# A change to a kernel

A Trainium2 kernel in raw Bass. Each change is traced through the code before it is run; then its result is given, and at the end why.

## The inputs

From the reference program:

~~~python
D_MODEL = 1024
BATCH = 1
SEQ = 256
DEPTH = 2
CHUNK = 64
HEAD_DIM = 64
SWA_HEADS = 8
SWA_KV_HEADS = 2
SWA_GROUP = SWA_HEADS // SWA_KV_HEADS
SWA_WINDOW = 128
SWA_WIN_CHUNKS = (SWA_WINDOW + CHUNK - 1) // CHUNK
RWKV_HEADS = 4
RWKV_W_RANK = 64
RWKV_A_RANK = 64
RWKV_G_RANK = 128
RWKV_GN_EPS = 64e-5
FOX_HEADS = 4
FOX_BLOCK = 128
DSA_HEADS = 4
IDX_HEADS = 4
IDX_DIM = 64
DSA_TOPK_MAX = 256
DSA_BLOCK = 128
D_FF = 2816
N_EXPERTS = 8
TOP_K = 2
D_FF_EXPERT = 1408
N_DENSE = (DEPTH + 1) // 2
N_MOE = DEPTH // 2
N_BRANCHES = 4
DN_ALPHA = (2 * DEPTH) ** 0.25
DN_BETA = (8 * DEPTH) ** -0.25
LN_EPS = 1e-5
ATTN_SCALE = HEAD_DIM ** -0.5
IDX_SCALE = IDX_DIM ** -0.5
IDX_W_SCALE = IDX_HEADS ** -0.5
SWA_Q = SWA_HEADS * HEAD_DIM
SWA_KV = SWA_KV_HEADS * HEAD_DIM
RWKV_W = RWKV_HEADS * HEAD_DIM
FOX_W = FOX_HEADS * HEAD_DIM
DSA_W = DSA_HEADS * HEAD_DIM
MIX_WIDTHS = (SWA_Q, RWKV_W, FOX_W, DSA_W)
MIX_WIDTH = SWA_Q + RWKV_W + FOX_W + DSA_W
D_IN = sum(IN_GROUPS)
def setup_inputs(seed=0):
    out = dict(first_inputs(seed))
    for name, value in second_inputs(seed + 1).items():
        if name != "x":
            out[name + "_2"] = value
    return out
def setup_inputs(seed=0):
    import zlib
    import numpy as np
    out = dict(_drawn_inputs(seed))
    spreads = {}
    factors = {'swa_sinks': 8.0,
     'rwkv_w_up': 8.0,
     'rwkv_a0': 7.995,
     'rwkv_k_k': 8.0,
     'rwkv_k_a': 3.975,
     'rwkv_gn_g': 4.98,
     'rwkv_gn_b': 7.933,
     'gate_bias': 3.769,
     'router_b': 4.769,
     'b_mod_2': 2.89,
     'norm_mix_2': 8.0,
     'moba_q_norm_2': 8.0,
     'moba_k_norm_2': 8.0,
     'moba_out_norm_2': 8.0,
     'diff_q_norm_2': 8.0,
     'diff_k_norm_2': 8.0,
     'diff_lambda_2': 4.545,
     'diff_subln_2': 8.0,
     'norm_ffn_2': 7.114}
    for name, (base, spread) in spreads.items():
        noise = np.random.default_rng([zlib.crc32(name.encode()), seed]).standard_normal(out[name].shape)
        drawn = base * np.exp(spread * noise) if base else spread * noise
        out[name] = __import__('jax').numpy.asarray(drawn.astype(out[name].dtype))
    for name, factor in factors.items():
        out[name] = (out[name] * factor).astype(out[name].dtype)
    return out
~~~

## The kernel

This version passes the check below. Parts that the changes do not touch are left out, as marked.

~~~python
from contextlib import ExitStack, contextmanager
import math
import numpy as np
import concourse.bass as bass
from concourse import mybir
F32 = mybir.dt.float32
U32 = mybir.dt.uint32
I32 = mybir.dt.int32
ALU = mybir.AluOpType
ACT = mybir.ActivationFunctionType
AX = mybir.AxisListType.X
P = 128
D = 1024
KT = D // P
SEQ = 256
NT = SEQ // P
DEPTH = 2
# ... lines 18 to 20 left out
FF = 1408
UNIT_FF = 256
FT = FF // P
STEPS = (FT + 1) // 2
FFN_STEPS = 2 * FF // UNIT_FF
# ... lines 26 to 31 left out
X_SLOTS, AHEAD = 11, 6
BEFORE_MOE = DEPTH * (13 + 16 + 4) + 3 * FFN_STEPS
# ... lines 34 to 48 left out
ROPE_HALF = 8
ROPE_THETA = 500000.0
SLOTS = 6
SLOT = 2048
UNIT = 256
# ... lines 54 to 59 stand in the diff
MOD_UNITS = 6 * D // UNIT
PARAMS = [("mu", 8), ("w0", 2), ("a0", 2), ("k_k", 2), ("k_a", 2), ("r_k", 2), ("gn_g", 2), ("gn_b", 2),
# ... lines 62 to 65 left out
N_PAR = sum(n for _, n in PARAMS)
# ... lines 67 to 86 left out
    def ready(self, kind, *key, back=0):
        value, looped = self.known.value[(kind, key)] if self.known else (1, False)
        if looped:
            step = self.known.per_turn[kind]
            return self.sem(kind), self.turn * step + (value + self.credit(kind) - back * step)
        return self.sem(kind), value
    @contextmanager
    def turns(self, eng, n, inner=None):
        before = dict(self.count)
# ... lines 96 to 107 left out
def build(nc, a, out, known):
    with ExitStack() as ctx:
        S = Signals(nc, ctx, known)
        made, ready = S.made, S.ready
        def sb(name, shape, dt=F32):
            return ctx.enter_context(nc.sbuf_tensor(name, shape, dt))
        ring = sb("ring", [P, SLOTS, SLOT])
        x = sb("x", [P, NT, D])
        xT = sb("xT", [P, KT, SEQ])
        oT = sb("oT", [P, 10, SEQ])
# ... lines 118 to 126 left out
        ident = sb("ident", [P, P])
# ... lines 128 to 140 left out
        trig_sin = sb("trig_sin", [P, NT, 2, ROPE_HALF])
        trig_cos = sb("trig_cos", [P, NT, ROPE_HALF])
        ARENA = 27700
        arena = sb("arena", [P, ARENA])
        psum = ctx.enter_context(nc.psum_tensor("psum", [P, 8, 512], F32))
        top = [0]
        def view(*shape, parts=P, at=None):
            n = int(np.prod(shape))
            o = top[0] if at is None else at
            if at is None:
                top[0] += n
            assert o + n <= ARENA, (o, n)
            v = arena[0:parts, o:o + n]
            names = "abcde"[:len(shape)]
            if len(shape) > 1:
                v = v.rearrange("p (%s) -> p %s" % (" ".join(names), " ".join(names)),
                                **{k: s for k, s in zip(names, shape)})
            return v
# ... lines 159 to 182 left out
        assert top[0] <= gate_at, top[0]
        par_rows = view(DEPTH, P, at=ARENA - DEPTH * P)
        zb = view(4, KT, SEQ, at=gate_at)
        top[0] = branch_end
        fox_t = view(4, SEQ)
        score, picked, part = view(NT, SEQ), view(2, SEQ), view(SEQ)
# ... lines 189 to 191 left out
        assert top[0] <= gate_at - 5 * D, top[0]
        wb_first = view(5, D, at=gate_at - 5 * D)
        top[0] = 0
        wb_last = view(5, D)
# ... lines 196 to 203 stand in the diff
        onehot, ranked, assigned = view(NT, 2, N_EXP), view(NT, 2, N_EXP), view(NT, N_EXP)
        rank, over, code = [view(NT, 2) for _ in range(3)]
        most, rounds, rounds_i = view(2), view(2), view(2).bitcast(I32)
        xsil, other = view(3, 256), view(WIDE)
        assert top[0] <= 8192
        top[0] = 8192 + 672
        hT, hx, acc, scatterT = view(FT, WIDE), view(2, 3, 256), view(NT, D), view(3, SEQ)
        assert top[0] <= ARENA - 3 * SLOT - MOD_UNITS * UNIT + NT * D
        top[0] = ARENA - 3 * SLOT - MOD_UNITS * UNIT + 2 * NT * D
        x_slots = [view(SLOT) for _ in range(X_SLOTS - SLOTS - 2)]
        gather, scatter = view(NT, WIDE), view(NT, WIDE)
        number_i = scatter[:, 0, :].bitcast(I32)
        x_slots = ([ring[:, (i + BEFORE_MOE) % SLOTS, :] for i in range(SLOTS)] + [oT[:, 0:8, :].rearrange("p a b -> p (a b)"),
                                                            xT[:].rearrange("p a b -> p (a b)")] + x_slots)
# ... lines 218 to 239 left out
        top[0] = 2560
# ... lines 241 to 243 left out
        ang = view(4, NT * ROPE_HALF)
# ... lines 245 to 253 left out
        mod_rows, mod_turned = view(6, 256, at=top[0] - 2048 - 256), view(P, at=top[0] - 512 - 256)
        assert top[0] <= ARENA - 3 * SLOT - MOD_UNITS * UNIT, top[0]
        top[0] = ARENA - 3 * SLOT - MOD_UNITS * UNIT
# ... lines 257 to 262 left out
        modw = view(3, SLOT, at=mod_at)
# ... lines 264 to 280 left out
        def unit_list(segment):
            kind, l = segment
            if kind == "in":
                w = kview(a["w_in"][l])
                for i in RWKV_IN + FILL_IN:
                    c = units1[i]
                    if c is None:
                        yield ("in", l, i), [(0, 64, w[:, :, IN_DSA + 256:IN_DSA + 320]),
                                             (64, 64, w[:, :, IN_DSA + 640:IN_DSA + 704]),
                                             (128, 64, w[:, :, IN_DSA + 320:IN_DSA + 384]),
                                             (192, 4, w[:, :, IN_DSA + 704:IN_DSA + 708]),
                                             (196, 4, w[:, :, IN_FOX + 768:IN_FOX + 772])]
                    else:
                        yield ("in", l, i), [(0, 256, w[:, :, c:c + 256])]
            elif kind == "gate":
                w = kview(a["w_in"][l])
                for cp in range(4):
                    for b in range(4):
                        c = IN_GATE + b * D + cp * 256
                        yield ("gate", l, cp, b), [(0, 256, w[:, :, c:c + 256])]
            elif kind in ("out", "out2"):
                w = kview(a["w_out" if kind == "out" else "w_out_2"][l])
                for k in range(4):
                    yield (kind, l, k), [(None, D, w[:, 2 * k:2 * k + 2, :])]
            elif kind == "in2":
                w = kview(a["w_in_2"][l])
                for i in ORDER2:
                    yield ("in2", l, i), [(0, 256, w[:, :, UNIT * i:UNIT * i + 256])]
        def dense_units(name, w1, w3, w2):
            for s in range(FFN_STEPS):
                yield (name, "w1", s), [(0, UNIT_FF, kview(w1)[:, :, s * UNIT_FF:(s + 1) * UNIT_FF])]
                yield (name, "w3", s), [(0, UNIT_FF, kview(w3)[:, :, s * UNIT_FF:(s + 1) * UNIT_FF])]
                yield (name, "w2", s), [(None, D, kview(w2)[:, 2 * s:2 * s + 2, :])]
        def expert_units():
            ks = [a[n][0].rearrange("e (k p) c -> p e k c", p=P) for n in ("exp_w1", "exp_w3")]
            fs = a["exp_w2"][0].rearrange("e (f p) d -> p e f d", p=P)
            for q in range(SETS):
# ... lines 318 to 325 left out
                for d in range(2):
                    for j in range(FT):
                        yield ("w2", q, d, j), [(1, 0, 512, fs[:, es_, j, 512 * d:512 * d + 512])]
        x_units = list(expert_units())
        x_place = {key: u for u, (key, _) in enumerate(x_units)}
        assert len(x_units) % X_SLOTS == 0
        def x_dmas(u):
            return SET * len(x_units[u][1])
        def x_landed(u, turn):
            mine = range(u % X_SLOTS, len(x_units), X_SLOTS)
            return turn * (16 * sum(x_dmas(v) for v in mine)) + 16 * sum(x_dmas(v) for v in mine if v <= u)
        segments = []
        for l in range(DEPTH):
            segments += [("in", l), ("gate", l), ("out", l), ("ffn1", l) if l == 0 else ("moe", l)]
        for l in range(DEPTH):
            segments += [("in2", l), ("out2", l), ("ffn2", l)]
        def dense_weights(seg, l):
# ... lines 343 to 348 stand in the diff
                n[0] += 1
                return (n[0] - 1) % SLOTS
            return take
        def barrier_of(eng):
            n = [0]
            def come():
                n[0] += 1
                eng.drain()
                eng.sem_inc(S.sem("phase_over"), 1)
                eng.wait_ge(S.sem("phase_over"), 4 * n[0])
# ... lines 359 to 363 left out
        def _(sp):
# ... lines 365 to 368 left out
            def load(unit, parts):
                slot = take()
                if len(order) >= SLOTS:
                    sp.wait_ge(*ready("pe_job", "unit", *order[-SLOTS][0]))
                for c0, n, src in parts:
# ... lines 374 to 378 left out
                    sp.dma_start(dst, src).then_inc(*made("slot%d" % slot, "unit", *unit, by=16))
                order.append((unit, 0))
            for seg, l in segments:
# ... lines 382 to 384 left out
                elif seg == "moe":
                    def load_expert_unit(u):
                        slot = x_slots[u % X_SLOTS]
# ... lines 388 to 393 left out
                    for u in range(AHEAD):
                        sp.wait_ge(*ready("pe_job", "unit", *order[u - SLOTS][0]))
# ... lines 396 to 400 left out
                    with S.turns(sp, n_rounds):
                        for u in range(AHEAD, n + AHEAD):
                            if u >= X_SLOTS:
                                sp.wait_ge(*ready("x_pe", "unit", *x_units[u - X_SLOTS][0]))
                            else:
                                sp.wait_ge(*ready("x_pe", "unit", *x_units[u - X_SLOTS + n][0], back=1))
# ... lines 407 to 414 left out
            for t in range(NT):
                sp.wait_ge(*ready("dve", "acc", "ffn2", DEPTH - 1, t))
# ... lines 417 to 419 left out
        def _(pool):
            barrier = barrier_of(pool)
            def step(ins, *key):
                ins.then_inc(*made("pool", *key))
                pool.wait_ge(S.sem("pool"), S.count["pool"])
# ... lines 425 to 428 left out
            pool.affine_select(out=ident[:], in_=ident[:], compare_op=ALU.not_equal, fill=1.0, base=0,
                               pattern=[[-1, P]], channel_multiplier=1).then_inc(*made("pool", "ident"))
# ... lines 431 to 468 left out
            def fetch_modulation(l):
                w_mod = kview(a["w_mod_2"][l])
                for j in range(MOD_UNITS):
                    if j >= 3:
                        pool.wait_ge(*ready("dve", "mod", l, j - 3))
                    pool.dma_start(modw[:, j % 3, :].rearrange("p (k c) -> p k c", k=KT),
                                   w_mod[:, :, j * UNIT:(j + 1) * UNIT]).then_inc(*made("modw%d" % (j % 3), l, j, by=16))
# ... lines 476 to 482 left out
            def turn_tables(l):
                pool.wait_ge(*ready("act", "trig"))
                for i, name in enumerate(("moba_q", "moba_k", "diff_q", "diff_k")):
                    pool.dma_start(turn_g[:, i].rearrange("p a b -> p (a b)"),
                                   a[HEAD_GAINS[name]][l][0:2 * ROPE_HALF].rearrange("(o d) -> o d", o=1)
                                   .broadcast_to([P, 2 * ROPE_HALF])).then_inc(*made("turn_g", l, by=16))
                pool.dma_start(lam_rows[:].rearrange("p i d -> p (i d)"),
                               a["diff_lambda_2"][l].rearrange("i d -> (i d)").rearrange("(o d) -> o d", o=1)
                               .broadcast_to([P, 256])).then_inc(*made("lam_rows", l, by=16))
# ... lines 492 to 528 left out
        def _(act):
            barrier = barrier_of(act)
            def step(ins, *key):
                ins.then_inc(*made("act", *key))
            def two(v):
                return v.rearrange("p (a b) -> p a b", a=2)
            def dma(dst, src):
                act.dma_start(dst, src).then_inc(*made("param", by=16))
            def load_rows(l, g, b, *key):
                for i, r in enumerate((g, b)):
# ... lines 539 to 549 stand in the diff
                                  .rearrange("o c (s f) -> o (c s) f", f=P)).then_inc(*made("mod_turned", l, by=16))
            def transposed(tag, t):
                act.wait_ge(*ready("pe_job", "xt", *tag, t))
                for j in range(2):
# ... lines 554 to 564 stand in the diff
                def xstep(ins, *key):
                    ins.then_inc(*made("x_act", *key))
                def keep_tokens(q):
                    for k in range(0, KT, 2):
                        act.wait_ge(*ready("x_pe", "gather", q, k))
                        xstep(act.copy(xgT[:, k, :], psum[:, 6, 0:WIDE]), "xg", q, k)
                def gate_block(q, c):
                    n = 256 if c < BLOCKS - 1 else P
                    act.wait_ge(*ready("x_pe", "h3", q, c))
# ... lines 574 to 577 left out
                    xstep(act.activation(xsil[:, :, 0:n], psum[:, 3 * (c % 2):3 * (c % 2) + 3, 0:n], ACT.Silu),
                          "silu", q, c)
                def keep_block(q, c):
                    n = min(2, FT - 2 * c)
                    act.wait_ge(*ready("x_pe", "turned", q, c))
# ... lines 583 to 615 left out
            def fill(l, n, banks):
                for _ in range(n):
                    j = filled[0] % FILLS
                    filled[0] += 1
                    bank = psum[:, banks[j % len(banks)], :]
# ... lines 621 to 670 left out
            def turned(l, i):
# ... lines 672 to 675 left out
            def load_params():
                act.wait_ge(*ready("slot2", "unit", "in", 0, 5))
# ... lines 678 to 707 left out
            for l in range(DEPTH):
# ... lines 709 to 772 left out
                step(act.activation(sq[:], psum[:, 5, :].rearrange("p (a b) -> p a b", a=2), ACT.Sqrt,
                                    bias=eps[:, 1:2], scale=1.0 / HD), "gn", l)
# ... lines 775 to 779 left out
                step(act.activation(fox_t[0:4, 1, :], fox_t[0:4, 1, :], ACT.Exp, scale=-1.0), "fox_exp", l)
# ... lines 781 to 786 left out
                fill(l, G[8], (0, 1))
                act.wait_ge(*ready("act", "filled", l, FILLS - 1))
# ... lines 789 to 794 stand in the diff
                transposed(("f1", l), 0)
                act.wait_ge(*ready("dve", "ln", "ln1", l, NT - 1))
                load_rows(l, a["ln_g"][l, 1], a["ln_b"][l, 1], "ln2", l)
                transposed(("f1", l), 1)
# ... lines 799 to 809 stand in the diff
                    experts()
# ... lines 811 to 817 left out
            def row_sum(which, l, t):
                act.wait_ge(*(ready("dve", "res", l, t) if which == "ffn" else ready("dve", "ln", "ln2", 1, t) if l == 0
                              else ready("dve", "acc", "ffn2", 0, t)))
# ... lines 821 to 823 left out
                step(act.activation(sd[:, t:t + 1], ss16[:, t:t + 1], ACT.Sqrt, bias=eps[:, 2:3],
                                    scale=1.0 / D), "rms", which, l, t)
            def modulate(which, l, t):
                i = 0 if which == "mix" else 1
                act.wait_ge(*ready("dve", "mod_ready", l))
                act.wait_ge(*ready("pe_job", "xt", which, l, t))
# ... lines 830 to 892 left out
            def keep_outs(l, p):
                act.wait_ge(*ready("pe_job", "ot2", l, p))
                step(act.activation(oT8[:, p, :], psum[:, 2, 0:SEQ], ACT.Copy,
                                    scale=prm(l, "moba_out" if p < 4 else "diff_sub")), "oT2", l, p)
# ... lines 897 to 991 left out
        def _(pe):
            barrier = barrier_of(pe)
            take = slot_of()
            def job(ins, *key):
                ins.then_inc(*made("pe_job", *key))
            def unit(*key):
                slot = take()
                pe.wait_ge(*ready("slot%d" % slot, "unit", *key))
                return ring[:, slot, :]
            def used(*key):
                S.also("pe_job", "unit", *key)
            def turn(src, tag, t, made_by=None):
                if made_by is not None:
                    pe.wait_ge(*ready("dve", *made_by, t))
                for k in range(KT):
                    ins = pe.transpose(psum[:, 2 * t + k // 4, (k % 4) * P:(k % 4) * P + P],
                                       src[:, t, k * P:k * P + P], ident[:])
                job(ins, "xt", *tag, t)
            def turn_scaled(which, l, t):
# ... lines 1011 to 1016 left out
                job(ins, "xt", which, l, t)
# ... lines 1018 to 1037 stand in the diff
                job(ins, "mod_columns", l)
            def spread(l):
# ... lines 1040 to 1049 left out
            def fill(l, n, banks):
                for _ in range(n):
                    j = filled[0] % FILLS
                    filled[0] += 1
                    bank = banks[j % len(banks)]
                    if bank in fill_in:
                        pe.wait_ge(*ready("act", "filled", l, fill_in[bank]))
# ... lines 1057 to 1061 left out
                    elif key in (("in", l, 2), ("in", l, 11)):
                        n_tok = P if key[2] == 2 else HD + 8
                        channel_tile(psum[:, bank, 0:256], w, 0, P)
                        for t in range(NT):
                            ins = token_tile(psum[:, bank, 256 + t * n_tok:256 + (t + 1) * n_tok], w, P, n_tok, t)
                    else:
                        for i in range(2):
                            ins = channel_tile(psum[:, bank, i * 256:i * 256 + 256], w, i * P, P)
                    job(ins, "fill", l, j)
                    used(*key)
                    fill_in[bank] = j
            filled, fill_in = [0], {}
            def channel_tile(dst, w, c0, m, act_t=xT):
                for k in range(KT):
                    ins = pe.matmul(dst, w[:, k * 256 + c0:k * 256 + c0 + m], act_t[:, k, :],
                                    start=(k == 0), stop=(k == KT - 1))
                return ins
            def token_tile(dst, w, c0, n, t, act_t=xT):
                for k in range(KT):
# ... lines 1081 to 1140 stand in the diff
                pe.matmul(psum[:, 5, 0:8], before[:], assigned[:, 0, :], start=True, stop=True)
                pe.matmul(psum[:, 5, 8:16], ones[:], assigned[:, 0, :], start=True, stop=False)
# ... lines 1143 to 1167 left out
                def spread_unit(key, k0, o, n):
                    slot = xunit(*key)
# ... lines 1170 to 1213 left out
                def down_unit(q, d, j):
# ... lines 1215 to 1220 left out
                    slot = xunit("w2", q, d, j)
# ... lines 1222 to 1444 left out
            for l in range(DEPTH):
                if l == 0:
                    pe.wait_ge(*ready("pool", "ident"))
                first = []
                for t in range(NT):
# ... lines 1450 to 1452 left out
                    pe.wait_ge(*ready("act", "xt", "b1", l, t))
# ... lines 1454 to 1643 left out
                def normalised(t):
                    turn(x, ("f1", l), t, ("ln", "ln1", l))
                    pe.wait_ge(*ready("act", "xt", "f1", l, t))
# ... lines 1647 to 1658 left out
            for l in range(DEPTH):
# ... lines 1660 to 1663 left out
                first = []
# ... lines 1665 to 1748 left out
        def _(dve):
            barrier = barrier_of(dve)
            def step(ins, *key):
                ins.then_inc(*made("dve", *key))
                dve.wait_ge(S.sem("dve"), S.count["dve"])
# ... lines 1754 to 1757 left out
            def free(ins, *key):
                ins.then_inc(*made("dve", *key))
            def two(v):
                return v.rearrange("p (a b) -> p a b", a=2)
            def norm_sums(src, t, *key):
                for h in range(2):
                    free(dve.bn_stats(stat[:, t, h, :], src[:, t, h * 512:h * 512 + 512]))
                dve.wait_ge(S.sem("dve"), S.count["dve"])
                step(dve.bn_aggr(mv[:, t, :], stat[:, t, :, :].rearrange("p h s -> p (h s)")), "var", *key, t)
            def norm_rows(src, t, *key):
                dve.wait_ge(*ready("act", "sd", *key, t))
                step(dve.reciprocal(rs[:, t:t + 1], sd[:, t:t + 1]))
                step(dve.scalar_tensor_tensor(out=x[:, t, :], in0=src[:, t, :], scalar=mv[:, t, 0:1],
                                              in1=rows[:, 0, :], op0=ALU.subtract, op1=ALU.mult))
                step(dve.scalar_tensor_tensor(out=x[:, t, :], in0=x[:, t, :], scalar=rs[:, t:t + 1],
                                              in1=rows[:, 1, :], op0=ALU.mult, op1=ALU.add), "ln", *key, t)
            def mod_columns(l, bank):
                dve.wait_ge(*ready("pe_job", "mod_columns", l))
                step(dve.tensor_tensor(modcol[:, l, :], psum[:, bank, 0:48], prm(l, "b_mod", 0, 48), ALU.add))
                for i, name in enumerate(("norm_mix", "norm_ffn")):
# ... lines 1778 to 1808 stand in the diff
                for h in range(2):
                    xh = x[:, t, h * 512:h * 512 + 512]
                    ys = psum[:, 4 + 2 * t + h, :]
                    if seg == "ffn1":
# ... lines 1813 to 1818 left out
            def experts():
                dve.wait_ge(*ready("pool", "numbers"))
                step(dve.tensor_tensor(onehot[:], number[:, 0:N_EXP].unsqueeze(1).unsqueeze(1)
                                       .broadcast_to([P, NT, 2, N_EXP]),
# ... lines 1823 to 1863 left out
                def gate_block(q, c):
                    n, o = (256, 256) if c < BLOCKS - 1 else (P, P)
                    dve.wait_ge(*ready("x_act", "silu", q, c))
                    dve.wait_ge(*ready("x_pe", "h3", q, c))
                    if c >= 2:
                        dve.wait_ge(*ready("x_pe", "turned", q, c - 2))
# ... lines 1870 to 1899 left out
            def angles():
                step(dve.tensor_copy(ang[:, 0, 0:NT], pos[:]))
                for t in range(NT):
                    step(dve.tensor_scalar(ang[:, 1, t * 8:t * 8 + 8], invf[:], ang[:, 0, t:t + 1], None, ALU.mult))
                for dst, quarter in ((1, 0.0), (2, 0.25)):
                    src = ang[:, 1, :] if dst == 1 else ang[:, 0, :]
                    if dst == 1:
                        step(dve.tensor_copy(ang[:, 0, :], ang[:, 1, :]))
                        src = ang[:, 0, :]
                    step(dve.tensor_scalar(ang[:, dst, :], src, 1.0 / (2 * math.pi), quarter, ALU.mult, ALU.add))
                    step(dve.tensor_copy(angi, ang[:, dst, :]))
                    step(dve.tensor_copy(angw[:, 0, :], angi))
                    step(dve.tensor_scalar(ang[:, dst, :], angw[:, 0, :], -TWO_PI_A, None, ALU.mult))
                    step(dve.tensor_tensor(ang[:, dst, :], ang[:, dst, :], src, ALU.add))
                    for cst in (TWO_PI_B, TWO_PI_C):
                        step(dve.scalar_tensor_tensor(out=ang[:, dst, :], in0=angw[:, 0, :], scalar=-cst,
                                                      in1=ang[:, dst, :], op0=ALU.mult, op1=ALU.add))
                    if dst == 2:
                        step(dve.tensor_scalar(ang[:, dst, :], ang[:, dst, :], math.pi / 2, None, ALU.add))
                    step(dve.tensor_scalar(angw[:, 1, :], ang[:, dst, :], math.pi, -2 * math.pi, ALU.is_gt, ALU.mult))
                    step(dve.tensor_tensor(ang[:, dst, :], ang[:, dst, :], angw[:, 1, :], ALU.add))
                    step(dve.tensor_scalar(angw[:, 1, :], ang[:, dst, :], -math.pi, 2 * math.pi, ALU.is_lt, ALU.mult))
                    step(dve.tensor_tensor(ang[:, dst, :], ang[:, dst, :], angw[:, 1, :], ALU.add))
                    step(dve.tensor_scalar(ang[:, dst, :], ang[:, dst, :], PI_IN, -PI_IN, ALU.min, ALU.max), "angles")
# ... lines 1924 to 2060 left out
            for l in range(DEPTH):
# ... lines 2062 to 2169 left out
                for qt, (k0, nk) in enumerate(KEYS):
                    dve.wait_ge(*ready("pe_job", "idx", l, qt))
                    for h2 in range(2):
                        for h in range(2):
# ... lines 2174 to 2177 left out
                            if h2 + h:
                                step(dve.tensor_tensor(score[:, qt, 0:nk], score[:, qt, 0:nk], part[:, 0:nk], ALU.add))
# ... lines 2180 to 2182 left out
                for c in range(KT):
                    dve.wait_ge(*ready("act", "sig", l, c))
                    dve.wait_ge(*ready("pe_job", "branch", l, c))
                    for b in range(2):
                        step(dve.tensor_tensor(two(prod[:, c % 2, b, :]), zb[:, 2 * b:2 * b + 2, c, :],
                                               two(psum[:, 4 + 2 * (c % 2) + b, :]), ALU.mult), "prod", l, c)
                    step(dve.tensor_tensor(prod[:, c % 2, 0, :], prod[:, c % 2, 0, :], prod[:, c % 2, 1, :], ALU.add))
# ... lines 2190 to 2195 stand in the diff
                        xs = x[:, t, h * 512:h * 512 + 512]
                        step(dve.scalar_tensor_tensor(out=xs, in0=xs, scalar=ALPHA, in1=psum[:, 4 + 2 * t + h, :],
# ... lines 2198 to 2203 left out
                if l == 1:
# ... lines 2205 to 2207 left out
                    step(dve.tensor_tensor(logit[:], psum[:, 4, 0:16].rearrange("p (t e) -> p t e", t=NT),
                                           router_b[:].unsqueeze(1).broadcast_to([P, NT, N_EXP]), ALU.add),
# ... lines 2210 to 2214 left out
                    step(dve.tensor_tensor(e2, top8[:, :, 1], top8[:, :, 0], ALU.subtract), "router_gap")
                    dve.wait_ge(*ready("act", "router_exp"))
                    step(dve.tensor_scalar(wts[:, :, 0], e2, 1.0, None, ALU.add))
# ... lines 2218 to 2224 stand in the diff
                        add_dense("ffn1", 0, t)
                        norm_sums(x, t, "ln2", 0)
# ... lines 2227 to 2229 left out
            def scaled(which, l, t):
                dve.wait_ge(*ready("act", "rms", which, l, t))
                step(dve.reciprocal(rs[:, t:t + 1], sd[:, t:t + 1]))
                step(dve.tensor_scalar(diag[:, t, :], ident[:], rs[:, t:t + 1], None, ALU.mult), "diag", which, l, t)
            def modulate(which, l, t):
                i = 0 if which == "mix" else 1
                dve.wait_ge(*ready("pe_job", "xt", which, l, t))
                for k in range(4):
                    free(dve.tensor_scalar(xT[:, k, t * P:t * P + P], psum[:, 2 * t, k * P:k * P + P],
# ... lines 2239 to 2350 left out
def kernel(**inputs):
# ... lines 2352 to 2354 left out
    _, known = program(arrays, None, bacc)
    nc, _ = program(arrays, known, bacc)
    r = run(nc, [arrays], core_ids=[0])
    return r.results[0]["out_0"]
~~~

## The check

Each version is built for the chip and then run in the instruction-level simulator with its race detector on. The run must end, and the outputs must be finite and agree with the reference within bounds. A version can fail by a data race, a semaphore race, a deadlock, NaN or inf, wrong values, a read of memory that it has not written, or a refusal by the build. The simulator fills memory that was never written with NaN and refuses most reads of bytes that still belong to an earlier tile.

## Change 1, to the kernel above

~~~diff
--- before.py
+++ after.py
@@ -54,6 +54,7 @@
 RWKV_IN = (3, 4, 5, 6)
 FILL_IN = (10, 11, 12, 7, 8, 9, 0, 1, 2)
 FILLS = len(FILL_IN) + 16
+FIRST_BANK, PAIR_BANK, SIDE_BANK, LAST_BANK = 2, 3, 0, 1
 MOD_HOME = {("ffn1", 0): 0, ("ffn2", 0): 1}
 PACK = 3 * P
 KEYS = [(0, P), (P, SEQ)]
@@ -196,8 +197,11 @@
         prod = view(2, 2, 512)
         mergedT = view(KT, SEQ, at=10 * D)
         top[0] = 0
-        sil = view(2, 512)
-        gT = view(3, 512)
+        gT = view(2, 512)
+        wsum1, wsum2, wsum4 = view(4, UNIT_FF), view(4, UNIT_FF), view(4, UNIT_FF)
+        part, hh, hidden = view(UNIT_FF), view(4, UNIT_FF), view(NT, UNIT_FF)
+        assert top[0] <= 8192
+        xsum = oT[:, 0:8, :].rearrange("p a b -> p (a b)").rearrange("p (i k t) -> p i k t", i=4, k=4)
         top[0] = 0
         xgT, yb = view(KT, WIDE), view(2, 3, 512)
         number, before = view(WIDE), view(P)
@@ -343,6 +347,15 @@
             if seg == "ffn1":
                 return a["ffn_w1"][0], a["ffn_w3"][0], a["ffn_w2"][0]
             return a["w_gate_2"][l], a["w_up_2"][l], a["w_down_2"][l]
+        ring_place, n_placed = {}, 0
+        for seg, l in segments:
+            if seg == "moe":
+                assert n_placed == BEFORE_MOE
+            else:
+                for unit_, _ in (dense_units((seg, l), *dense_weights(seg, l)) if seg in ("ffn1", "ffn2")
+                                 else unit_list((seg, l))):
+                    ring_place[unit_] = n_placed % SLOTS
+                    n_placed += 1
         def slot_of():
             n = [0]
             def take():
@@ -539,11 +552,10 @@
                     act.dma_start(rows[:, i, :], r.rearrange("(o d) -> o d", o=1).broadcast_to([P, D]))\
                         .then_inc(*made("rows", *key, by=16))
             def keep_mod_rows(l):
-                act.wait_ge(*ready("pe_job", "mod_rows", l, 0))
+                act.wait_ge(*ready("pe_job", "mod_rows", l))
                 step(act.copy(mod_rows[0:97, 0:4, :].rearrange("p c f -> p (c f)"),
-                              psum[0:97, 2:4, :].rearrange("p b f -> p (b f)")), "mod_kept", l)
-                act.wait_ge(*ready("pe_job", "mod_rows", l, 1))
-                step(act.copy(mod_rows[0:97, 4:6, :].rearrange("p c f -> p (c f)"), psum[0:97, 1, :]), "mod_kept", l)
+                              psum[0:97, 0:2, :].rearrange("p b f -> p (b f)")), "mod_kept", l)
+                step(act.copy(mod_rows[0:97, 4:6, :].rearrange("p c f -> p (c f)"), psum[0:97, 3, :]), "mod_kept", l)
                 act.wait_ge(*ready("act", "mod_kept", l))
                 for g in range(4):
                     act.dma_start(mod_turned[12 * g:12 * g + 12, :], mod_rows[32 * g:32 * g + 1]
@@ -554,11 +566,22 @@
                     step(act.copy(xT[:, 4 * j:4 * j + 4, t * P:t * P + P],
                                   psum[:, 2 * t + j, :].rearrange("p (a b) -> p a b", a=4)), "xt", *tag, t)
             def dense(key):
-                for s in range(FFN_STEPS):
-                    act.wait_ge(*ready("pe_job", "h1", *key, s))
+                def keep_hidden(s):
+                    act.wait_ge(*ready("pe_job", "turned", *key, s))
                     if s >= 2:
-                        act.wait_ge(*ready("dve", "g", *key, s - 2))
-                    step(act.activation(sil[:, s % 2, :], psum[:, (2 * s) % 4, :], ACT.Silu), "silu", *key, s)
+                        act.wait_ge(*ready("pe_job", "down", *key, s - 2))
+                    step(act.copy(gT[:, s % 2, :], psum[:, FIRST_BANK, :]), "gT", *key, s)
+                act.wait_ge(*ready("pe_job", "h1", *key, 0))
+                step(act.activation(hh[:, 0:4:2, :], two(psum[:, 0, :]), ACT.Silu), "silu", *key, 0)
+                for s in range(1, FFN_STEPS):
+                    act.wait_ge(*ready("pe_job", "P1", *key, s))
+                    if s >= 2:
+                        act.wait_ge(*ready("dve", "C11", *key, s - 1))
+                    step(act.copy(part[:], psum[:, FIRST_BANK, 0:UNIT_FF]), "P1", *key, s)
+                    keep_hidden(s - 1)
+                    act.wait_ge(*ready("dve", "C21", *key, s))
+                    step(act.activation(hh[:, 0:4:2, :], hh[:, 0:4:2, :], ACT.Silu), "silu", *key, s)
+                keep_hidden(FFN_STEPS - 1)
             def experts():
                 act.wait_ge(*ready("dve", "rounds"))
                 n_rounds = act.value_load(rounds_i[0:1, 0:1], min_val=1, max_val=3)
@@ -789,6 +812,11 @@
                 for c in range(KT):
                     step(act.activation(zb[:, :, c, :], zb[:, :, c, :], ACT.Sigmoid), "sig", l, c)
                 barrier()
+                if l == 0:
+                    act.wait_ge(*ready("dve", "angles"))
+                    for side, sign in ((0, -1.0), (1, 1.0)):
+                        step(act.activation(trig_sin[:, :, side, :], two(ang[:, 1, :]), ACT.Sin, scale=sign))
+                    step(act.activation(trig_cos[:], two(ang[:, 2, :]), ACT.Sin), "trig")
                 warm_roots("ln1", l)
                 norm_root(0, "ln1", l)
                 norm_root(1, "ln1", l)
@@ -799,11 +827,6 @@
                 if l == 1:
                     act.wait_ge(*ready("dve", "router_gap"))
                     step(act.activation(e2, e2, ACT.Exp), "router_exp")
-                if l == 0:
-                    act.wait_ge(*ready("dve", "angles"))
-                    for side, sign in ((0, -1.0), (1, 1.0)):
-                        step(act.activation(trig_sin[:, :, side, :], two(ang[:, 1, :]), ACT.Sin, scale=sign))
-                    step(act.activation(trig_cos[:], two(ang[:, 2, :]), ACT.Sin), "trig")
                 if l == 0:
                     feed_forward("ffn1", 0)
                 else:
@@ -1018,20 +1041,14 @@
             def modulated(which, l, t):
                 pe.wait_ge(*ready("dve", "modulated", which, l, t))
                 pe.wait_ge(*ready("act", "modulated", which, l, t))
-            def add_mod(l, part_):
-                key = [k for k in MOD_HOME if MOD_HOME[k] == l][0]
-                if part_ == 0:
-                    pe.wait_ge(*ready("dve", "mod", l, MOD_UNITS - 1))
-                    pe.wait_ge(*ready("act", "silu", *key, FFN_STEPS - 2))
-                    pe.wait_ge(*ready("dve", "g", *key, FFN_STEPS - 2))
-                else:
-                    pe.wait_ge(*ready("dve", "g", *key, FFN_STEPS - 1))
-                for c in ((0, 1, 2, 3), (4, 5))[part_]:
-                    dst = psum[:, (2, 2, 3, 3, 1, 1)[c], (c % 2) * 256:(c % 2) * 256 + 256]
+            def add_mod(l):
+                pe.wait_ge(*ready("dve", "mod", l, MOD_UNITS - 1))
+                for c in range(6):
+                    dst = psum[:, (0, 0, 1, 1, 3, 3)[c], (c % 2) * 256:(c % 2) * 256 + 256]
                     for g in range(4):
                         ins = pe.matmul(dst[32 * g:32 * g + 1, :], ones[:, 0:1], pmod[:, 6 * g + c, :],
                                         start=True, stop=True)
-                job(ins, "mod_rows", l, part_)
+                job(ins, "mod_rows", l)
             def turn_mod(l, bank):
                 pe.wait_ge(*ready("mod_turned", l))
                 ins = pe.transpose(psum[:, bank, 0:48], mod_turned[0:48, :], ident[0:48, 0:48])
@@ -1081,60 +1098,84 @@
                     ins = pe.matmul(dst, act_t[:, k, t * P:t * P + P], w[:, k * 256 + c0:k * 256 + c0 + n],
                                     start=(k == 0), stop=(k == KT - 1))
                 return ins
-            def down(key, s, w2, tiles=(0, 1)):
-                last = s == FFN_STEPS - 1
-                pe.wait_ge(*ready("dve", "g", *key, s))
-                for f in range(2):
+            def down(key, s, w2, tiles=(0, 1), fs=(0, 1)):
+                for f in fs:
                     for t in tiles:
                         for h in range(2):
                             ins = pe.matmul(psum[:, 4 + 2 * t + h, :],
-                                            gT[:, s % 3, f * 256 + t * P:f * 256 + t * P + P],
+                                            gT[:, s % 2, f * 256 + t * P:f * 256 + t * P + P],
                                             w2[:, f * D + h * 512:f * D + h * 512 + 512],
-                                            start=(s == 0 and f == 0), stop=(last and f == 1))
-                if tiles[-1] == 1:
-                    job(ins, "down", *key, s)
-                    used(key, "w2", s)
-                elif last:
-                    job(ins, "sum", *key)
+                                            start=(s == 0 and f == 0), stop=(s == FFN_STEPS - 1 and f == 1))
+                return ins
+            def downed(ins, key, s):
+                job(ins, "down", *key, s)
+                used(key, "w2", s)
+            def product(bank, half, a_blk, b_blk):
+                dst = psum[:, bank, half * UNIT_FF:half * UNIT_FF + UNIT_FF]
+                for k in range(4):
+                    ins = pe.matmul(dst, a_blk[:, k, :], b_blk[:, k, :], start=(k == 0), stop=(k == 3))
+                return ins
             def first_step(key, hand_over):
                 wt = [unit(key, w, 0) for w in ("w1", "w3")]
                 for t in range(NT):
                     hand_over(t)
                     for i in range(2):
-                        for f in range(2):
-                            for k in range(KT):
-                                ins = pe.matmul(psum[:, i, f * 256 + t * P:f * 256 + t * P + P],
-                                                wt[i][:, k * 256 + f * P:k * 256 + f * P + P],
-                                                xT[:, k, t * P:t * P + P], start=(k == 0), stop=(k == KT - 1))
+                        ins = token_tile(psum[:, i, t * 256:t * 256 + 256], wt[i], 0, 256, t)
                         if t == 1:
                             job(ins, ("h1", "h3")[i], *key, 0)
                             used(key, ("w1", "w3")[i], 0)
+            def turn_hidden(key, s):
+                pe.wait_ge(*ready("dve", "g", *key, s))
+                if s < FFN_STEPS - 1:
+                    pe.wait_ge(*ready("act", "P1", *key, s + 1))
+                for f in range(2):
+                    for t in range(NT):
+                        o = f * 256 + t * P
+                        ins = pe.transpose(psum[:, FIRST_BANK, o:o + P], hidden[:, t, f * P:f * P + P], ident[:])
+                job(ins, "turned", *key, s)
             def dense(key, hand_over):
                 first_step(key, hand_over)
+                a11, a12, a21, a22 = [xT[:, 4 * (i % 2):4 * (i % 2) + 4, P * (i // 2):P * (i // 2) + P]
+                                      for i in range(4)]
                 w2 = unit(key, "w2", 0)
+                last = FFN_STEPS - 1
                 for s in range(1, FFN_STEPS):
-                    for i, (w, what, eng) in enumerate((("w1", "silu", "act"), ("w3", "g", "dve"))):
-                        b = (2 * s + i) % 4
-                        if s >= 2:
-                            pe.wait_ge(*ready(eng, what, *key, s - 2))
-                        wt = unit(key, w, s)
-                        for f in range(2):
-                            ins = channel_tile(psum[:, b, f * 256:f * 256 + 256], wt, f * P, P)
-                        job(ins, "h1" if i == 0 else "h3", *key, s)
-                        used(key, w, s)
-                    if s < FFN_STEPS - 1:
-                        down(key, s - 1, w2)
-                        w2 = unit(key, "w2", s)
-                last = FFN_STEPS - 1
+                    w1, w3 = [unit(key, w, s).rearrange("p (k c) -> p k c", k=KT) for w in ("w1", "w3")]
+                    job(product(FIRST_BANK, 0, a11, w1[:, 0:4, :]), "P1", *key, s)
+                    if s >= 2:
+                        pe.wait_ge(*ready("dve", "C11", *key, s - 1))
+                    product(PAIR_BANK, 0, a12, w1[:, 4:8, :])
+                    pe.wait_ge(*ready("dve", "xsums", *key))
+                    pe.wait_ge(*ready("dve", "wsums", key, s))
+                    job(product(PAIR_BANK, 1, xsum[:, 1], wsum2), "P26", *key, s)
+                    used(key, "w1", s)
+                    if s >= 2:
+                        pe.wait_ge(*ready("dve", "C22", *key, s - 1))
+                    else:
+                        pe.wait_ge(*ready("act", "silu", *key, 0))
+                    product(SIDE_BANK, 1, xsum[:, 2], w3[:, 0:4, :])
+                    job(product(SIDE_BANK, 0, xsum[:, 0], wsum1), "P75", *key, s)
+                    turn_hidden(key, s - 1)
+                    job(product(LAST_BANK, 1, a22, wsum4), "P4", *key, s)
+                    job(product(LAST_BANK, 0, xsum[:, 3], w3[:, 4:8, :]), "P34", *key, s)
+                    used(key, "w3", s)
+                    pe.wait_ge(*ready("act", "gT", *key, s - 1))
+                    if s < last:
+                        downed(down(key, s - 1, w2), key, s - 1)
+                    else:
+                        down(key, s - 1, w2, (0,))
+                    w2_old, w2 = w2, unit(key, "w2", s)
+                down(key, last - 1, w2_old, (1,), (0,))
+                turn_hidden(key, last)
                 if key in MOD_HOME:
-                    add_mod(MOD_HOME[key], 0)
-                down(key, last - 1, w2, (0,))
-                w2_last = unit(key, "w2", last)
-                down(key, last, w2_last, (0,))
+                    add_mod(MOD_HOME[key])
+                else:
+                    downed(down(key, last - 1, w2_old, (1,), (1,)), key, last - 1)
+                pe.wait_ge(*ready("act", "gT", *key, last))
+                job(down(key, last, w2, (0,)), "sum", *key)
                 if key in MOD_HOME:
-                    add_mod(MOD_HOME[key], 1)
-                down(key, last - 1, w2, (1,))
-                down(key, last, w2_last, (1,))
+                    downed(down(key, last - 1, w2_old, (1,), (1,)), key, last - 1)
+                downed(down(key, last, w2, (1,)), key, last)
             def experts():
                 pe.wait_ge(*ready("pool", "numbers"))
                 pe.wait_ge(*ready("dve", "assigned"))
@@ -1778,31 +1819,78 @@
                     sc = modcol[:, l, 8 + 24 * i:16 + 24 * i]
                     step(dve.scalar_tensor_tensor(out=sc, in0=sc, scalar=1.0, in1=prm(l, name, 0, 8), op0=ALU.add,
                                                   op1=ALU.mult), "mod_ready", l)
-            def modulation(l, j):
-                for i in (j, j + 1):
-                    dve.wait_ge(*ready("modw%d" % (i % 3), l, i))
-                for k in range(KT):
+            def modulation(l, first, end):
+                for m in range(first, end):
+                    j, k = 2 * (m // KT), m % KT
                     for i in (j, j + 1):
                         w = modw[:, i % 3, k * UNIT:(k + 1) * UNIT]
                         if k == 0:
+                            dve.wait_ge(*ready("modw%d" % (i % 3), l, i))
                             free(dve.tensor_scalar(pmod[:, i, :], w, cond[:, 0:1], None, ALU.mult))
                         else:
                             dve.wait_ge(S.sem("dve"), S.count["dve"] - 1)
                             free(dve.scalar_tensor_tensor(out=pmod[:, i, :], in0=w, scalar=cond[:, k:k + 1],
                                                           in1=pmod[:, i, :], op0=ALU.mult, op1=ALU.add),
                                  "mod", l, i)
+            def weight_sums(key, s):
+                for w in ("w1", "w3"):
+                    dve.wait_ge(*ready("slot%d" % ring_place[key, w, s], "unit", key, w, s))
+                w1, w3 = [ring[:, ring_place[key, w, s], :].rearrange("p (k c) -> p k c", k=KT) for w in ("w1", "w3")]
+                if s >= 2:
+                    dve.wait_ge(*ready("pe_job", "P75", *key, s - 1))
+                step(dve.tensor_tensor(wsum1[:], w3[:, 0:4, :], w1[:, 0:4, :], ALU.subtract))
+                free(dve.tensor_tensor(w3[:, 0:4, :], w3[:, 4:8, :], w3[:, 0:4, :], ALU.subtract))
+                step(dve.tensor_tensor(wsum2[:], w3[:, 4:8, :], wsum1[:], ALU.subtract))
+                if s >= 2:
+                    dve.wait_ge(*ready("pe_job", "P4", *key, s - 1))
+                free(dve.tensor_tensor(wsum4[:], w1[:, 4:8, :], wsum2[:], ALU.subtract), "wsums", key, s)
+            def token_sums(key):
+                a11, a12, a21, a22 = [xT[:, 4 * (i % 2):4 * (i % 2) + 4, P * (i // 2):P * (i // 2) + P]
+                                      for i in range(4)]
+                if key[0] == "ffn1":
+                    dve.wait_ge(*ready("act", "xt", "f1", 0, 1))
+                else:
+                    dve.wait_ge(*ready("act", "modulated", "ffn", key[1], 1))
+                    dve.wait_ge(*ready("dve", "modulated", "ffn", key[1], 1))
+                step(dve.tensor_tensor(xsum[:, 0], a21, a22, ALU.add))
+                free(dve.tensor_tensor(xsum[:, 2], a11, a21, ALU.subtract))
+                step(dve.tensor_tensor(xsum[:, 1], xsum[:, 0], a11, ALU.subtract))
+                free(dve.tensor_tensor(xsum[:, 3], a12, xsum[:, 1], ALU.subtract), "xsums", *key)
             def dense(key):
-                for s in range(FFN_STEPS):
+                def some_modulation(i):
+                    if key in MOD_HOME and i < n_some:
+                        every = KT * MOD_UNITS // 2
+                        modulation(MOD_HOME[key], every * i // n_some, every * (i + 1) // n_some)
+                n_some = 2 * FFN_STEPS - 2
+                weight_sums(key, 1)
+                token_sums(key)
+                dve.wait_ge(*ready("act", "silu", *key, 0))
+                dve.wait_ge(*ready("pe_job", "h3", *key, 0))
+                free(dve.tensor_tensor(hidden[:], hh[:, 0:4:2, :], two(psum[:, 1, :]), ALU.mult), "g", *key, 0)
+                some_modulation(0)
+                for s in range(1, FFN_STEPS):
+                    dve.wait_ge(*ready("act", "P1", *key, s))
+                    dve.wait_ge(*ready("pe_job", "P26", *key, s))
+                    dve.wait_ge(*ready("dve", "g", *key, s - 1))
+                    step(dve.tensor_tensor(hh[:, 0:2, :], two(psum[:, PAIR_BANK, :]),
+                                           part[:].unsqueeze(1).broadcast_to([P, 2, UNIT_FF]), ALU.add), "C11", *key, s)
+                    dve.wait_ge(*ready("pe_job", "P75", *key, s))
+                    step(dve.tensor_tensor(hh[:, 2, :], hh[:, 1, :], psum[:, SIDE_BANK, UNIT_FF:2 * UNIT_FF], ALU.add))
+                    step(dve.tensor_tensor(hh[:, 1:4:2, :], hh[:, 1:3, :], psum[:, SIDE_BANK, 0:UNIT_FF].unsqueeze(1)
+                                           .broadcast_to([P, 2, UNIT_FF]), ALU.add), "C22", *key, s)
+                    if s + 1 < FFN_STEPS:
+                        weight_sums(key, s + 1)
+                    else:
+                        some_modulation(2 * s - 1)
+                    dve.wait_ge(*ready("pe_job", "P34", *key, s))
+                    step(dve.tensor_tensor(hh[:, 1:3, :], hh[:, 1:3, :], two(psum[:, LAST_BANK, :]), ALU.add),
+                         "C21", *key, s)
+                    if s + 1 < FFN_STEPS:
+                        some_modulation(2 * s - 1)
                     dve.wait_ge(*ready("act", "silu", *key, s))
-                    dve.wait_ge(*ready("pe_job", "h3", *key, s))
-                    if s >= 3:
-                        dve.wait_ge(*ready("pe_job", "down", *key, s - 3))
-                    free(dve.tensor_tensor(gT[:, s % 3, :], sil[:, s % 2, :], psum[:, (2 * s + 1) % 4, :],
-                                           ALU.mult), "g", *key, s)
-                    if key in MOD_HOME and s < FFN_STEPS - 1:
-                        pairs = MOD_UNITS // 2
-                        for j in range(pairs * s // (FFN_STEPS - 1), pairs * (s + 1) // (FFN_STEPS - 1)):
-                            modulation(MOD_HOME[key], 2 * j)
+                    dve.wait_ge(*ready("pe_job", "turned", *key, s - 1))
+                    free(dve.tensor_tensor(hidden[:], hh[:, 0:4:2, :], hh[:, 1:4:2, :], ALU.mult), "g", *key, s)
+                    some_modulation(2 * s)
             def add_dense(seg, l, t):
                 key = (seg, l)
                 dve.wait_ge(*(ready("pe_job", "sum", *key) if t == 0 else ready("pe_job", "down", *key, FFN_STEPS - 1)))
@@ -2190,6 +2278,8 @@
                     step(dve.tensor_tensor(mergedT[:, c, :], prod[:, c % 2, 0, 0:256], prod[:, c % 2, 0, 256:512],
                                            ALU.add), "merged", l)
                 barrier()
+                if l == 0:
+                    angles()
                 def residual(t):
                     dve.wait_ge(*ready("pe_job", "out", l, t))
                     for h in range(2):
@@ -2218,7 +2308,6 @@
                     step(dve.reciprocal(wts[:, :, 0], wts[:, :, 0]))
                     step(dve.tensor_tensor(wts[:, :, 1], wts[:, :, 0], e2, ALU.mult))
                 if l == 0:
-                    angles()
                     dense(("ffn1", 0))
                     dve.wait_ge(*ready("rows", "ln2", 0))
                     for t in range(NT):
~~~

### Trace

1. Hunks in diff order.
   - Constants: banks `FIRST 2, PAIR 3, SIDE 0, LAST 1`.
   - Views from arena 0: `gT` 1024 words, three `wsum` of 1024 each, `part` 256, `hh` 1024, `hidden` 512. `xsum` is laid over `oT[:, 0:8]`.
   - `ring_place`: unit to ring slot.
   - ACT `keep_mod_rows`: banks 0, 1 and 3.
   - ACT `dense`: keeps P1, gT and silu.
   - ACT Sin moves up, behind the barrier.
   - PE `add_mod`, `down`, `product`, `turn_hidden`, `dense`.
   - DVE `modulation`, `weight_sums`, `token_sums`, `dense`. `angles()` moves up behind the barrier.

2. Does the algebra hold? Call the w1 halves B11, B21 and the w3 halves B12, B22. `wsum1` = B12−B11, `wsum2` = B22−wsum1, `w3[:, 0:4]` becomes B22−B12, and `wsum4` = B21−wsum2. `xsum` holds S1=a21+a22, S2=S1−a11, S3=a11−a21 and S4=a12−S2, at indices 0, 1, 2, 3. PAIR+P1 gives hh0=C11 and hh1=P1+P6. hh2=hh1+P7. Then hh1+=P5 and hh3=hh2+P5=C22. LAST adds P3 to hh1 (C12) and the negated P4 to hh2 (C21). This is Winograd's form with correct signs. `hh[0:4:2]` holds the w1 products of both token tiles, and `hh[1:4:2]` the w3 products.

3. Ring slots. FFN_STEPS = 11. Before the MoE there are 33 + 33 + 33 = 99 units, and BEFORE_MOE = 66 + 33 = 99, so the assert holds. DVE reads w1/w3 and overwrites half of w3. SP reloads a slot only after `used(key, "w1", s)` or the w3 one, both placed after PE's `ready("dve", "wsums", key, s)`. That orders DVE's accesses before the reload. Unit w1(s+1) needs the slot of w1(s−1), already released, so the prefetch does not block. At s=10, w2(10) needs w2(8), released in step 9. No cycle here.

4. PSUM banks at s=1, 5, 10.
   - Bank 2: P1(s) is written; ACT copies it to `part`; `turn_hidden(s-1)` waits for `("act", "P1", s)`; ACT copies gT; PE waits for `("act", "gT", s-1)` before the next step's P1.
   - Bank 3 waits for C11(s−1).
   - Bank 0 waits for silu 0 when s=1, otherwise C22(s−1).
   - Bank 1 is written after `turn_hidden(s-1)`, whose wait on g(s−1) follows C21(s−1), and for s=1 follows the read of bank 1.
   
   Two halves of one bank are filled one after the other, each complete before the other's `start`. The Trainium skill's PSUM page makes a second start harmful only to a group still open in that bank and quadrant. Closed.

5. SBUF buffers inside the FFN. `part` rewrite waits for C11(s−1). `hh[0:2]` rewrite waits for g(s−1). `hidden` waits for turned(s−1). gT has two slots: `keep_hidden(10)` waits for down(8), and down(9) still reads slot 1 while slot 0 is filled. `wsum1`/`wsum2` wait for P75, and `wsum4` for P4. The delayed tile-1 part of down(9) comes before down(10) on tile 1, so starts and stops stay in order. Closed.

6. Modulation. 96 items are split over n_some = 20 calls. Indices 0, 1..19 are all reached; 20 is skipped by `i < n_some`. The two interleaved chains are safe with `count - 1`, since at most the newest increment is outstanding and it belongs to the other chain or to another operation. `add_mod` waits for mod unit 23 and follows g(10), so banks 0, 1 and 3 have been read. ACT's copies match the mapping `(0, 0, 1, 1, 3, 3)`.

7. `ang` and the move of Sin. The left-out views start at 2560, and the `wsum` views now cover 1024 to 4096. May DVE write a `wsum` over `ang` before ACT reads it? DVE passes `ready("act", "sd", ...)` of ln1 before `dense`, and ACT issues those roots after Sin on its strict FIFO. That closes it. Whether `ang` touches `mergedT` (10240 to 12288), still read by PE after the barrier, depends on lines left out.

8. `xsum` over `oT`. PE's last reads of `oT` precede the residuals that DVE waits for. In the MoE, `oT` is a slot only later. Closed.

9. Names. Is any new name already in use? The context has `score, picked, part = view(NT, SEQ), view(2, SEQ), view(SEQ)` after `top[0] = branch_end`. The change later executes `part, hh, hidden = view(UNIT_FF), ...` in the same function `build`. Engine bodies are closures of `build` and look up `part` when they run. Unless the block decorators run at definition before the view lines, which they do not since they stand below, DVE's index code `score[:, qt, 0:nk], part[:, 0:nk]` now uses the new view. Both are 256 words wide, so the shape raises nothing.

10. Where does it point? 1024 + 3·1024 = 4096, so the index partial sums now go to arena 4096 to 4352 instead of past `branch_end`. That range lies inside `wb_last` (0 to 5120), and inside the branch buffers if they extend that far. The old placement past `branch_end` kept `part` disjoint from all of them. The index products are formed for both layers, while PE, ACT and the DMA queues work on branches. The waits around the index code are `ready("pe_job", "idx", l, qt)`. The new `part` users in the FFN are ordered, but whether the old user has a wait fitted to this place is open. Which tile holds 4096 at that moment, and when `wb_last` is loaded, is in left-out lines; so is any further definition of `part`.

11. Operand legality. Each new DVE operation has at most one PSUM input; the operands of PE's `product` are 128 by 128 and 128 by 256 fp32; broadcasts are on inputs only. Nothing to refuse. Space: 5888 ≤ 8192.

12. Weighing. The FFN rewrite is consistent in values, banks and waits. The one fault found is the rebinding of `part`, which moves the index scratch into arena storage that branch tiles and `wb_last` share. If anything live sits there, the first sign is DVE's write unordered against another engine's or a DMA's access; wrong scores or branch values are the second form. A pass remains possible if that range is dead during indexing. The forecast is a data race, with moderate confidence.

Verdict before the run: it fails with a data race (chance of passing: 36 in 100).

### Result

The version passed the check. It also gave the right result on a Trainium2 chip.

## Why change 1 passed

A near version failed with a data race:

~~~text
PsumBankConflict: PSUM bank conflict (core 0): DVE READ(psum) and the earlier PE WRITE(psum) both use PSUM bank 0, partitions 0-31, and nothing orders them: the earlier instruction is PE instruction #1298 and engine DVE is only synchronized with PE instructions through #1294.
Prior Instruction I-4948 :  PE Matmult out=[dt.float32@psum_set:[[4096, 128], [1, 256]]] in=[dt.float32@arena_set+1792:[[27700, 128], [1, 256]], dt.float32@oT_set+384:[[2560, 128], [1, 128]]] start_tensor_calc=False stop_tensor_calc=True tile_size=(128, 128) tile_position=(0, 0)  update:S[pe_job]++1
[cut]
~~~

From that version to this one:

~~~diff
--- before.py
+++ after.py
@@ -1154,6 +1154,6 @@
                     else:
                         pe.wait_ge(*ready("act", "silu", *key, 0))
-                    job(product(SIDE_BANK, 1, xsum[:, 2], w3[:, 0:4, :]), "P7", *key, s)
-                    job(product(SIDE_BANK, 0, xsum[:, 0], wsum1), "P5", *key, s)
+                    product(SIDE_BANK, 1, xsum[:, 2], w3[:, 0:4, :])
+                    job(product(SIDE_BANK, 0, xsum[:, 0], wsum1), "P75", *key, s)
                     turn_hidden(key, s - 1)
                     job(product(LAST_BANK, 1, a22, wsum4), "P4", *key, s)
@@ -1838,5 +1838,5 @@
                 w1, w3 = [ring[:, ring_place[key, w, s], :].rearrange("p (k c) -> p k c", k=KT) for w in ("w1", "w3")]
                 if s >= 2:
-                    dve.wait_ge(*ready("pe_job", "P5", *key, s - 1))
+                    dve.wait_ge(*ready("pe_job", "P75", *key, s - 1))
                 step(dve.tensor_tensor(wsum1[:], w3[:, 0:4, :], w1[:, 0:4, :], ALU.subtract))
                 free(dve.tensor_tensor(w3[:, 0:4, :], w3[:, 4:8, :], w3[:, 0:4, :], ALU.subtract))
@@ -1875,7 +1875,6 @@
                     step(dve.tensor_tensor(hh[:, 0:2, :], two(psum[:, PAIR_BANK, :]),
                                            part[:].unsqueeze(1).broadcast_to([P, 2, UNIT_FF]), ALU.add), "C11", *key, s)
-                    dve.wait_ge(*ready("pe_job", "P7", *key, s))
+                    dve.wait_ge(*ready("pe_job", "P75", *key, s))
                     step(dve.tensor_tensor(hh[:, 2, :], hh[:, 1, :], psum[:, SIDE_BANK, UNIT_FF:2 * UNIT_FF], ALU.add))
-                    dve.wait_ge(*ready("pe_job", "P5", *key, s))
                     step(dve.tensor_tensor(hh[:, 1:4:2, :], hh[:, 1:3, :], psum[:, SIDE_BANK, 0:UNIT_FF].unsqueeze(1)
                                            .broadcast_to([P, 2, UNIT_FF]), ALU.add), "C22", *key, s)
~~~

The easiest place to break is bank 0, which holds two products at once. PE runs `product(SIDE_BANK, 1, ...)` and then `job(product(SIDE_BANK, 0, xsum[:, 0], wsum1), "P75", *key, s)`. DVE waits for `"P75"` before its first read of `SIDE_BANK`, so neither half is being written while DVE reads.

The near version signalled `"P7"` after the first product, and DVE read the upper half while PE was still filling the lower. The message fits exactly. The PE write starts at PSUM word 0, reads `arena_set+1792` (`wsum1` at 1024 plus 3·256) and `oT_set+384` (`xsum[:, 0]`, k=3), and has stop set. It is the fourth matmul of P5, #1298. DVE was synchronized only through #1294, four earlier, which is P7's last matmul. The DVE read is likely the `hh[:, 2, :]` addition.

The rule comes from the message and from the Trainium skill's PSUM page: ordering is owed per bank and quadrant, not per address, so disjoint columns do not help. Bank 3 (`"P26"`) and bank 1 (`"P34"`) also signal DVE's read only after the second product. Bank 2 is handed between PE and ACT by `"P1"`, `"turned"` and `"gT"`. The page says such a collision raises an error on silicon; the near version on a chip is not run.

The trace in hindsight. Steps 10 and 12 went wrong. Step 9 is right: the rebinding by `part, hh, hidden = view(UNIT_FF), ...` is real, and the passing version has it: the index scratch now sits at 4096 to 4352. Step 10 turned that into a fault although it quoted no second access to those words. "If anything live sits there" was counted as evidence. The printed user, `score[:, qt, 0:nk], part[:, 0:nk]`, is on DVE, and no printed line on another engine touches that range during indexing, so the forecast had no pair to stand on. The run showed no conflict.

Step 4 passed over the real risk. It asked who must finish before a bank is rewritten, and whether a second `start` harms the first half, but not whether a reader enters between two products in one bank. `"P75"` on PE and on DVE closes this; step 5 names it only for the rewrite of `wsum1` and `wsum2`, never for the read of bank 0.

Step 8 says `oT` is a MoE slot "only later". That holds for `ffn1`; the `segments` list puts both `ffn2` after the MoE.

To carry over. When one PSUM bank takes two products in its two halves, check that the reader on another engine waits for the second product, even if it reads only the first half, or that the second product waits for the reader. A name rebound to other storage supports a forecast of a race only once a second, unordered access to those words can be named.
